# A change to a kernel

A Trainium2 kernel in raw Bass. Each change is traced through the code before it is run; then its result is given, and at the end why.

## The inputs

From the reference program:

~~~python
D_MODEL = 1024
BATCH = 1
SEQ = 256
DEPTH = 2
CHUNK = 64
GDN_HEADS = 4
GDN_DK = 128
GDN_DV = 128
CONV_K = 4
GDN_QK = GDN_HEADS * GDN_DK
GDN_V = GDN_HEADS * GDN_DV
CONV_CH = 2 * GDN_QK + GDN_V
SWA_Q_HEADS = 8
SWA_KV_HEADS = 2
SWA_HEAD_DIM = 64
SWA_Q = SWA_Q_HEADS * SWA_HEAD_DIM
SWA_KV = SWA_KV_HEADS * SWA_HEAD_DIM
WINDOW = 128
WINDOW_CHUNKS = WINDOW // CHUNK
ROT_DIM = SWA_HEAD_DIM // 4
ROPE_THETA = 500000.0
D_FF = 3584
N_EXPERTS = 8
TOP_K = 2
EPS = 1e-6
IN_SPLITS = (GDN_QK, GDN_QK, GDN_V, GDN_V, GDN_HEADS, GDN_HEADS,
             SWA_Q, SWA_KV, SWA_KV, D_MODEL, D_MODEL)
IN_WIDTH = sum(IN_SPLITS)
kernel_name = "hybrid_gdn_swa_moe_block"
~~~

The reference program's inputs, by name, type and shape:

~~~text
x: float32 [1, 256, 1024]
c: float32 [1, 1024]
positions: int32 [1, 256]
ada_w: float32 [2, 1024, 6144]
ada_b: float32 [2, 6144]
norm_mix_w: float32 [2, 1024]
norm_ffn_w: float32 [2, 1024]
w_in: float32 [2, 1024, 4872]
conv_w: float32 [2, 4, 1536]
a_log: float32 [2, 4]
dt_bias: float32 [2, 4]
gdn_norm_w: float32 [2, 128]
sinks: float32 [2, 8]
w_a_out: float32 [2, 512, 1024]
w_b_out: float32 [2, 512, 1024]
w_mix_out: float32 [2, 1024, 1024]
ffn_w_gate: float32 [1, 1024, 3584]
ffn_w_up: float32 [1, 1024, 3584]
ffn_w_down: float32 [1, 3584, 1024]
router_w: float32 [1, 1024, 8]
router_b: float32 [1, 8]
moe_w_gate: float32 [1, 8, 1024, 3584]
moe_w_up: float32 [1, 8, 1024, 3584]
moe_w_down: float32 [1, 8, 3584, 1024]
final_norm_w: float32 [1024]
~~~

## The kernel

This version passes the check below. Parts that the changes do not touch are left out, as marked.

~~~python
import math
from contextlib import ExitStack
import numpy as np
import concourse.bass as bass
from concourse import mybir
F32 = mybir.dt.float32
F32R = mybir.dt.float32r
BF16 = mybir.dt.bfloat16
I32 = mybir.dt.int32
ALU = mybir.AluOpType
ACT = mybir.ActivationFunctionType
AX = mybir.AxisListType
P = 128
# ... lines 14 to 17 left out
def build_program(nc, x, c, positions, ada_w, ada_b, norm_mix_w, norm_ffn_w, w_in, conv_w, a_log,
                  dt_bias, gdn_norm_w, sinks, w_a_out, w_b_out, w_mix_out, ffn_w_gate, ffn_w_up,
                  ffn_w_down, router_w, router_b, moe_w_gate, moe_w_up, moe_w_down, final_norm_w, out):
    D = x.shape[2]
    T = x.shape[1]
    L = ada_w.shape[0]
    KO = D // P
    TB = T // P
    NCH = T // CHUNK
    H = a_log.shape[1]
# ... lines 28 to 32 left out
    F = ffn_w_gate.shape[2]
    E = moe_w_gate.shape[1]
    FC = F // 512
    ROT = DH // 4
    HALF = ROT // 2
# ... lines 38 to 40 left out
    CTAPS = conv_w.shape[1]
# ... lines 42 to 67 left out
        for cc in range(2):
            units.append((("wb", l, cc), True))
        for cc in range(2):
# ... lines 71 to 88 left out
    split_keys = [k for k, pe_ in units if pe_]
    s_of = {k: n for n, k in enumerate(split_keys)}
    U0, S0 = len(units), len(split_keys)
    MU = 6 * FC
    NS_MIX, NS_FFN, NS_MOE = 2, 3, 3
# ... lines 94 to 100 stand in the diff
        free_at.append(last_in[b] + 1 if b in last_in else None)
        last_in[b] = s
    assert not ada1 and U0 % RING == 0 and MU % RING == 0 and S0 % NS_MOE == 0 and MU % NS_MOE == 0
    moe_units = []
    for fc in range(FC):
# ... lines 106 to 114 left out
    def unit_dram(key):
# ... lines 116 to 129 left out
        if kind == "mix":
            cc, kh = key[2:]
# ... lines 132 to 138 left out
    with ctx:
        def sb(name, shape, dt=F32, where=ctx):
            return where.enter_context(nc.sbuf_tensor(name, shape, dt))
        def sem(name):
            return ctx.enter_context(nc.semaphore(name))
        ps = [ctx.enter_context(nc.psum_tensor(f"bank{b}", [P, 512], F32)) for b in range(8)]
# ... lines 145 to 147 left out
        xs = sb("xs", [P, TB, D])
        hT_hi = sb("hT_hi", [P, KO, T], F32R)
        hT_lo = sb("hT_lo", [P, KO, T], F32R)
        ident = sb("ident", [P, P])
# ... lines 152 to 162 left out
        pick = sb("pick", [P, 2 * NQ - 1])
        adac = sb("adac", [P, L, 48])
# ... lines 165 to 174 stand in the diff
        rope = sb("rope", [P, TB, 2, HALF])
        stat = sb("stat", [P, 16])
        ba = sb("ba", [P, TB, 8])
        gb = sb("gb", [P, 6, TB, H])
# ... lines 179 to 187 left out
        work = sb("work", [P, 17152], F32, gm)
        gm.close()
        def wk(at, *shape):
            n = int(np.prod(shape))
            v = work[:, at:at + n]
            if len(shape) == 2:
                return v.rearrange("p (a b) -> p a b", a=shape[0])
            if len(shape) == 3:
# ... lines 196 to 206 stand in the diff
        qkv = wk(0, 16, T)
        qT, kT, vT, zT = (qkv[:, 4 * i:4 * i + 4, :] for i in range(4))
# ... lines 209 to 239 left out
        m_gt = wk(2048, D)
        m_dg = wk(14080, KO, P)
        m_xt = wk(13056, 4, 512)
# ... lines 243 to 246 left out
        f_tmp = sb("f_tmp", [P, KO, T], F32, gf)
# ... lines 248 to 251 left out
        f_gt = sb("f_gt", [P, D], F32, gf)
# ... lines 253 to 256 left out
        e_tmp = sb("e_tmp", [P, KO, T], F32, ge)
        e_acc = sb("e_acc", [P, TB, D], F32, ge)
# ... lines 259 to 265 left out
        e_y = sb("e_y", [P, D], F32, ge)
# ... lines 267 to 269 left out
        e_gt = sb("e_gt", [P, D], F32, ge)
        fw_row = sb("fw_row", [P, D], F32, ge)
        upper = sb("upper", [P, P], F32, ge)
        slots = sb("slots", [P, P], F32, ge)
        lg = sb("lg", [P, 12, TB, E], F32, ge)
        rsm = sb("rsm", [P, 24, E], F32, ge)
# ... lines 276 to 284 left out
        x_in = sem("x_in")
# ... lines 286 to 290 left out
        dve_c = sem("dve_chain")
        act_c = sem("act_chain")
# ... lines 293 to 300 stand in the diff
        ada_sum = sem("ada_rows_in_psum")
        ada_row = sem("ada_rows_ready")
        ada_ps = sem("ada_cols_in_psum")
        ada_s = sem("ada_cols_ready")
        ssq = sem("square_sums")
        rstd_s = sem("rstd_ready")
        xn_s = sem("xn_ready")
        xnT = sem("xn_turned")
# ... lines 309 to 315 stand in the diff
        qkv_s = sem("qkvz_ready")
        sq_s = sem("qk_squares")
# ... lines 318 to 321 left out
        beta_a = sem("beta_args")
# ... lines 323 to 366 left out
        xf_s = sem("channel_mixer_added")
# ... lines 368 to 377 left out
        mix_s = sem("mix_added")
# ... lines 379 to 382 left out
        logit_ps = sem("logits_in_psum")
# ... lines 384 to 409 left out
        for u, (key, _) in enumerate(units):
            level[u % RING] += 16 * (G if key[0] == "wb" else 1)
            landed_at.append(level[u % RING])
        COL_NM, COL_NF, COL_CONV = 0, L * KO, 2 * L * KO
# ... lines 414 to 425 left out
        def _(sp):
            sp.dma_start(xs[:], x[0].rearrange("(b p) d -> p b d", p=P)).then_inc(x_in, 16)
# ... lines 428 to 434 left out
            sp.wait_ge(zeroed, 1)
# ... lines 436 to 439 left out
            sp.dma_start(prm_b[L * 48 + KO:L * 48 + KO + L, :], gdn_norm_w).then_inc(setup_in, 16)
            def load(u):
                key = units[u][0]
                if u >= RING:
                    sp.wait_ge(taken, u - RING + 1)
# ... lines 445 to 452 left out
                else:
                    src, k = unit_dram(key)
                    dst = ring[:, u % RING, :].rearrange("p (k n) -> p k n", k=k)
                    sp.dma_start(dst, src).then_inc(landed[u % RING], 16)
            for u in range(RING):
                load(u)
            for tb in range(TB):
                sp.dma_start(pos_i[:, tb:tb + 1],
                             positions[0, tb * P:(tb + 1) * P].unsqueeze(1)).then_inc(setup_b, 16)
            sp.dma_start(head_rows[:, 0:L * H],
                         a_log.rearrange("l h -> (l h)").partition_broadcast(P)).then_inc(setup_b, 16)
            sp.dma_start(head_rows[:, L * H:2 * L * H],
# ... lines 465 to 475 stand in the diff
                load(u)
            def expert_loads(item, e):
                for n, (kind, fc, half) in enumerate(moe_units):
                    sp.wait_ge(taken, U0 + n - RING + 1 + item * MU)
# ... lines 480 to 491 left out
            sp.wait_ge(route_s, 1)
# ... lines 493 to 497 left out
            sp.dma_start(fw_row[:], final_norm_w.partition_broadcast(P)).then_inc(fin_s, 16)
            sp.wait_ge(out_s, 1)
            sp.dma_start(out[0].rearrange("(b p) d -> p b d", p=P), e_acc[:]).then_inc(stored, 16)
            sp.wait_ge(stored, 16)
        @block.gpsimd
        def _(pool):
            n_chain = [0]
            def link(ins):
                n_chain[0] += 1
                ins.then_inc(pool_c, 1)
                pool.wait_ge(pool_c, n_chain[0])
# ... lines 509 to 524 left out
            pool.tensor_copy(one_c[:], ones[:, 0:1]).then_inc(consts, 1)
# ... lines 526 to 550 left out
            for l in range(L):
                pool.wait_ge(sw_s, 6 * (l + 1))
                cs = [rope[:, :, i, :].unsqueeze(2).to_broadcast([P, TB, 10, HALF]) for i in range(2)]
# ... lines 554 to 560 left out
                pool.tensor_tensor(x2, pr[2], pr[3], ALU.add).then_inc(rot_s, 1)
            pool.wait_ge(mix_s, 4 * L)
# ... lines 563 to 569 left out
        def _(act):
            n_chain = [0]
            def link(ins):
                n_chain[0] += 1
                ins.then_inc(act_c, 1)
                act.wait_ge(act_c, n_chain[0])
            done = [0]
            def hi(n, u_wait, ring_slot, buf, free):
# ... lines 578 to 580 left out
                act.copy(w_hi[buf][:], ring[:, ring_slot, :]).then_inc(hi_ready, 1)
            def ahead(key, by=1):
                upto = min(s_of[key] + by, S0 - 1)
                while done[0] <= upto:
                    s = done[0]
                    u = u_of[split_keys[s]]
                    hi(s, landed_at[u], u % RING, buf_of[s], free_at[s])
                    done[0] += 1
            def product(key, by=1):
                ahead(key, by)
                act.wait_ge(split_used, s_of[key] + 1)
# ... lines 592 to 599 stand in the diff
                act.activation(stat[:, 2:4], stat[:, 0:2], ACT.Sqrt, bias=eps_c[:, 0:1],
                               scale=1.0 / D).then_inc(rstd_s, 1)
            def h_high(m, tmp):
                for kp in range(4):
                    act.wait_ge(hmod, 4 * m + kp + 1)
                    act.copy(hT_hi[:, 2 * kp:2 * kp + 2, :], tmp[:, 2 * kp:2 * kp + 2, :]).then_inc(h_hi_s, 1)
            act.wait_ge(cols_s, 1)
# ... lines 607 to 620 stand in the diff
                def silu_of(j):
                    act.wait_ge(conv_s, 6 * l + j + 1)
# ... lines 623 to 629 left out
                for j in range(6):
# ... lines 631 to 633 left out
                    act.copy(raw[j % 2][:, :, PAD:], ps[j % 2][:].rearrange("p (a b) -> p a b", a=2)).then_inc(raw_s, 1)
# ... lines 635 to 646 left out
                for tb in range(TB):
                    act.copy(a_qk[:, tb, NQH:NQH + G, :],
                             ps[tb][:, 0:P].rearrange("p (g d) -> p g d", g=G)).then_inc(sw_s, 1)
                    act.copy(a_v[:, tb, :], ps[tb][:, P:2 * P]).then_inc(sw_s, 1)
# ... lines 651 to 656 left out
                act.wait_ge(beta_a, l + 1)
# ... lines 658 to 661 left out
                act.activation(gb[:, 4], gb[:, 4], ACT.Ln, bias=one_c[:, 0:1]).then_inc(beta_e, 1)
# ... lines 663 to 669 left out
                act.copy(a_kT, ps[2][:, 0:T]).then_inc(att_a, 1)
# ... lines 671 to 707 left out
                for n in range(4):
                    act.wait_ge(tok_ps, 4 * l + n + 1)
                    dst = (v_tok, k_tok)[n // 2][:, n % 2]
                    act.copy(dst.rearrange("p h d -> p (h d)"), ps[2 + n][:]).then_inc(tok_s, 1)
                for j in range(5):
                    gate(j)
                for n in range(NCH):
# ... lines 715 to 717 left out
                    act.copy(v_new[rows].rearrange("p h d -> p (h d)"), ps[5][rows, :]).then_inc(vn_s, 1)
# ... lines 719 to 734 left out
                ahead(("wa", l, 0), 0)
                act.wait_ge(oaf, l + 1)
                act.copy(oa_hi[:], OT).then_inc(oa_h, 1)
                ahead(("wa", l, 1), 0)
                for cc in range(2):
                    ahead(("mix", l, cc, 0), 0)
# ... lines 741 to 750 stand in the diff
                        if i >= 2:
                            act.wait_ge(fh_s, i - 1)
                        act.activation(f_g[i % 2][:].rearrange("p a b -> p (a b)"), ps[0][:],
                                       ACT.Silu).then_inc(fs_s, 1)
                    def f_high(i):
                        if i >= 2:
                            act.wait_ge(split_used, s_of[("fd", i - 2)] + 1)
                        act.wait_ge(fh_s, i + 1)
                        act.copy(f_hi[i % 2][:], f_h[:]).then_inc(fhh_s, 1)
                    for i in range(2 * FC):
                        f_silu(i)
                        ahead(("fu", i), 2)
                        f_high(i)
# ... lines 764 to 772 stand in the diff
            act.copy(xg_hi[:], e_xf[:]).then_inc(xgh_s, 1)
            act.copy(stat[:, 9:10], one_c[:]).then_inc(ms_s, 1)
            act.wait_ge(route_s, 1)
            n_items = act.value_load(meta[0:1, 0:1], min_val=E, max_val=E + 3)
            def copy_y(i):
                act.wait_ge(cb_ps, 4 * i + 1)
                act.wait_ge(split_used, S0 + MU * i)
                for n in range(2):
                    act.copy(e_y[:, n * 512:(n + 1) * 512], ps[6 + n][:]).then_inc(y_c, 1)
            with act.Fori(0, n_items) as i:
                def split(p):
# ... lines 784 to 786 left out
                    act.copy(w_hi[p % NS_MOE][:], ring[:, p % RING, :]).then_inc(hi_ready, 1)
# ... lines 788 to 790 left out
                for p, (kind, fc, half) in enumerate(moe_units):
                    if p + 2 < MU:
                        split(p + 2)
                    if kind == "g" and half == 1:
                        act.wait_ge(split_used, MU * i + (S0 + p + 1))
                        act.wait_ge(mh_s, FC * i + max(fc, 1))
                        act.activation(e_g[fc % 2][:], ps[2 * (fc % 2)][:], ACT.Silu).then_inc(ms_s, 1)
                    f = turned_after.get(p)
                    if f is not None:
                        act.wait_ge(mt_ps, FC * i + (f + 2))
                        act.wait_ge(split_used, MU * i + (S0 + (mp[("d", f - 2, 1)] + 1 if f >= 2 else 0)))
                        act.copy(h_hi[f % 2][:].rearrange("p a b -> p (a b)"), ps[4][:]).then_inc(mhh_s, 1)
                    if (kind, fc, half) == ("d", FC - 2, 1):
                        act.wait_ge(ga_s, 2 * i + 4)
# ... lines 805 to 812 stand in the diff
                pe.matmul(o, xh, wh, start=start, stop=False)
                pe.matmul(o, xh, wl, start=False, stop=False)
                return pe.matmul(o, xl, wh, start=False, stop=stop)
# ... lines 816 to 819 left out
            def parts(key, k):
                pe.wait_ge(taken, u_of[key] + 1)
# ... lines 822 to 834 left out
            def tokens(tb):
                return slice(tb * P, (tb + 1) * P)
            def turn_x(m, xn):
                pe.wait_ge(xn_s, 2 * m + 2)
                for kp in range(4):
                    for k in range(2):
                        for tb in range(TB):
# ... lines 842 to 851 stand in the diff
                ins.then_inc(split_used, 1)
            def gate_row(n, dg, banks):
# ... lines 854 to 860 left out
            pe.transpose(ps[0][:, 0:P], prm_a, ident[:])
            pe.transpose(ps[0][:, P:2 * P], prm_b, ident[:]).then_inc(prm_t, 1)
            for l in range(L):
                if l == 0:
                    pe.wait_ge(cols_s, 1)
                    for q in range(NQA):
# ... lines 867 to 879 stand in the diff
                if l == 0:
                    pe.wait_ge(ada_s, 1)
# ... lines 882 to 888 stand in the diff
                for kh in range(2):
                    wh, wl = parts(("swq", l, kh), 4)
                    for tb in range(TB):
                        for kk in range(4):
                            ko = 4 * kh + kk
                            ins = by_token(ps[2 + tb][:], hT_hi[:, ko, tokens(tb)], hT_lo[:, ko, tokens(tb)],
# ... lines 895 to 1088 left out
                for kh in range(2):
                    pe.wait_ge(y_s, 2 * l + kh + 1)
                    for cc in range(2):
                        wh, wl = parts(("mix", l, cc, kh), 4)
                        for tb in range(TB):
                            for kk in range(4):
                                ko = 4 * kh + kk
                                ins = by_token(ps[2 * cc + tb][:], hT_hi[:, ko, tokens(tb)], hT_lo[:, ko, tokens(tb)],
                                               wh[:, kk, :], wl[:, kk, :], ko == 0, ko == KO - 1)
# ... lines 1098 to 1104 stand in the diff
                        for tb in range(TB):
                            for hf in range(2):
                                for ft in range(2):
                                    cs = slice(hf * 512, (hf + 1) * 512)
                                    ins = by_token(ps[4 + 2 * tb + hf][:], f_hi[i % 2][:, ft, tokens(tb)],
                                                   f_lo[i % 2][:, ft, tokens(tb)], wh[:, ft, cs], wl[:, ft, cs],
                                                   i == 0 and ft == 0, i == 2 * FC - 1 and ft == 1)
                        ins.then_inc(split_used, 1)
# ... lines 1113 to 1119 stand in the diff
                        if i:
                            f_down(i - 1)
                        if i < NQ:
                            ada_piece(1, i, 3, i == 0, i == NQ - 1)
                        if i == NQ:
                            ada_turn(3, 3)
# ... lines 1126 to 1139 stand in the diff
            pe.matmul(ps[5][:, E:2 * E], ones[:], sel[0], start=True, stop=False).then_inc(cb_ps, 1)
            pe.matmul(ps[5][:, E:2 * E], upper[:], sel[1], start=False, stop=True)
            pe.matmul(ps[5][:, 2 * E:3 * E], ones[:], sel[0], start=True, stop=False)
            pe.matmul(ps[5][:, 2 * E:3 * E], ones[:], sel[1], start=False, stop=True).then_inc(pos_ps, 1)
            pe.wait_ge(route_s, 1)
            n_items = pe.value_load(meta[0:1, 0:1], min_val=E, max_val=E + 3)
            def gather(piece, done):
                pe.wait_ge(ga_s, done)
                for k in range(4):
                    for tb in range(TB):
                        ko = 4 * piece + k
# ... lines 1151 to 1165 left out
            with pe.Fori(0, n_items) as i:
                for p, (kind, fc, half) in enumerate(moe_units):
                    b = p % NS_MOE
                    pe.wait_ge(taken, MU * i + (U0 + p + 1))
                    if kind in "gu":
                        if p == 0:
                            pe.wait_ge(xg_s, i + 1)
                        if half == 0:
                            pe.wait_ge(ms_s if kind == "g" else mh_s, FC * i + max(fc, 1))
                        wh, wl = (w[b][:].rearrange("p (k n) -> p k n", k=4) for w in (w_hi, w_lo))
                        bank = ps[2 * (fc % 2) + (kind == "u")]
                        for kk in range(4):
                            ko = 4 * half + kk
                            ins = by_token(bank[:], xg_hi[:, ko, :], xg_lo[:, ko, :], wh[:, kk, :], wl[:, kk, :],
                                           ko == 0, ko == KO - 1)
                    else:
                        if half == 0:
                            pe.wait_ge(mhl_s, FC * i + (fc + 2))
# ... lines 1184 to 1186 left out
                        for hf in range(2):
                            for ft in range(2):
                                f = 2 * half + ft
                                cs = slice(hf * 512, (hf + 1) * 512)
# ... lines 1191 to 1219 left out
        def _(dve):
            n_chain = [0]
            def mark(ins):
                n_chain[0] += 1
                ins.then_inc(dve_c, 1)
                return n_chain[0]
            def link(ins):
                dve.wait_ge(dve_c, mark(ins))
            def f32(t):
                return t.bitcast(F32)
            def wide(ap, shape, axis):
                return ap.unsqueeze(axis).to_broadcast(shape)
            done = [0]
            def take(u):
                key = units[u][0]
                if key[0] != "ada":
                    s = s_of[key]
                    dve.wait_ge(hi_ready, s + 1)
                    dve.tensor_tensor(w_lo[buf_of[s]][:], ring[:, u % RING, :], f32(w_hi[buf_of[s]][:]),
                                      ALU.subtract).then_inc(taken, 1)
# ... lines 1240 to 1267 left out
            def ahead(key, by=1):
                take_upto(u_of[split_keys[min(s_of[key] + by, S0 - 1)]])
            def product(key, by=1):
                ahead(key, by)
                dve.wait_ge(split_used, s_of[key] + 1)
            def norm(m, xn):
                l, which = divmod(m, 2)
                w_at = (COL_NF if which else COL_NM) + l * KO
                link(dve.scalar_tensor_tensor(wsc[:], adac[:, l, (1 + 3 * which) * KO:(2 + 3 * which) * KO], 1.0,
                                              cols[:, w_at:w_at + KO], ALU.add, ALU.mult))
                dve.wait_ge(rstd_s, m + 1)
                link(dve.reciprocal(stat[:, 4:6], stat[:, 2:4]))
# ... lines 1280 to 1287 stand in the diff
                        ko = 2 * kp + k
                        sh = 3 * which * KO + ko
# ... lines 1290 to 1300 stand in the diff
            def gate_copy(n, gt, banks):
                dve.wait_ge(gt_ps, n)
# ... lines 1303 to 1324 left out
            for cpart in (c1, c2, c3):
                link(dve.scalar_tensor_tensor(ang[:, 0, :], ang[:, 2, :], -cpart, ang[:, 0, :], ALU.mult, ALU.add))
            cosines = ang[:, 0, :].rearrange("p (t k e) -> p t k e", t=TB, k=2)[:, :, 1, :]
# ... lines 1328 to 1338 stand in the diff
                dve.tensor_tensor(adac[:, l, 4 * q0:4 * q1].rearrange("p (q t) -> p q t", t=4),
                                  ps[bank][:, 0:48].rearrange("p (t q) -> p q t", t=4)[:, q0:q1],
                                  cols[:, COL_AB + 48 * l + 4 * q0:COL_AB + 48 * l + 4 * q1]
                                  .rearrange("p (q t) -> p q t", t=4), ALU.add).then_inc(ada_s, 1)
            take_upto(u_of[("ada", 0, NQA - 1, 1)])
            for l in range(L):
                if l == 0:
                    ada_columns(1, 0, 0, 0, NQA)
                    dve.wait_ge(ada_s, 1)
# ... lines 1348 to 1364 stand in the diff
                    at = [0, 0]
                    for tap in range(CTAPS):
                        for t in range(2):
                            cc = COL_CONV + l * CTAPS * 12 + tap * 12 + 2 * j + t
# ... lines 1369 to 1371 left out
                            else:
                                dve.wait_ge(dve_c, at[t])
# ... lines 1374 to 1398 left out
                def evacuate(tb):
                    keys, per = P * (tb + 1), 4 // (tb + 1)
                    am, sm = (am0, am1)[tb], smax[:, tb]
                    for n in range(NQH // per):
                        t = T_SCORE[tb] + n
                        dve.wait_ge(att_ps, NTASK * l + t + 1)
                        dve.scalar_tensor_tensor(a_s[tb][:, n * per:(n + 1) * per, :],
                                                 ps[t % 4][:].rearrange("p (h k) -> p h k", h=per), float(DH) ** -0.5,
                                                 wide(am[:], [P, per, keys], 1), ALU.mult, ALU.add).then_inc(att_d, 1)
# ... lines 1408 to 1469 left out
                for lev in range(1, 6):
# ... lines 1471 to 1478 left out
                    for tb in range(TB):
# ... lines 1480 to 1484 left out
                        dve.tensor_tensor(XT[:, heads, :], XT[:, heads, :],
                                          ps[2 + tb][:].rearrange("p (h c) -> p h c", h=H),
                                          ALU.subtract).then_inc(xx_s, 1)
                for n in range(NCH):
                    tb, par = divmod(n, 2)
                    rows = slice(par * CHUNK, (par + 1) * CHUNK)
                    if n:
                        dve.wait_ge(ks_ps, 3 * l + n)
                        dve.tensor_tensor(resid[rows].rearrange("p h d -> p (h d)"),
                                          v_tok[rows, tb].rearrange("p h d -> p (h d)"), ps[4][rows, :],
                                          ALU.subtract).then_inc(res_s, 1)
# ... lines 1496 to 1528 left out
                dve.tensor_tensor(oa_lo[:], OT, f32(oa_hi[:]), ALU.subtract).then_inc(oa_s, 1)
# ... lines 1530 to 1532 left out
                for cc in range(2):
# ... lines 1534 to 1536 left out
                    gated(0, cc, ((6, 7), (4, 5))[cc], y_tmp)
                    dve.wait_ge(yb_s, 4 * l + 3 + cc)
                    dve.tensor_tensor(y_sum[:, half, :], y_sum[:, half, :], y_tmp, ALU.add).then_inc(y_sum_s, 1)
                    ahead(("mix", l, cc, 0), 0)
                    dve.wait_ge(y_hi_s, 2 * l + cc + 1)
# ... lines 1542 to 1554 stand in the diff
                    modulate(1, f_tmp)
                    for i in range(2 * FC):
                        ahead(("fg", i), 2)
                        dve.wait_ge(fs_s, i + 1)
                        product(("fu", i), 2)
# ... lines 1560 to 1564 left out
                        dve.tensor_tensor(f_lo[i % 2][:], f_h[:], f32(f_hi[i % 2][:]), ALU.subtract).then_inc(fhl_s, 1)
                        if i == NQ:
# ... lines 1567 to 1573 stand in the diff
                            cs = slice(hf * 512, (hf + 1) * 512)
                            ins = dve.tensor_tensor(f_xn[:, tb, cs], ps[4 + 2 * tb + hf][:], f_gt[:, cs], ALU.mult)
# ... lines 1576 to 1593 stand in the diff
                link(dve.tensor_tensor(lg[:, 1], lg[:, 1], wide(rsm[:, 0, :], by_tok, 1), ALU.mult))
                link(dve.tensor_reduce(lg[:, 10, :, 0:1], lg[:, 1], AX.X, ALU.max))
# ... lines 1596 to 1600 left out
            dve.tensor_tensor(lg[:, 6], lg[:, 2], lg[:, 4], ALU.add).then_inc(sel_s, 1)
            dve.tensor_tensor(lg[:, 8, :, 0:1], top2, top1, ALU.subtract).then_inc(lg_s, 1)
# ... lines 1603 to 1647 left out
            def gathered(piece, n):
                dve.wait_ge(ga_ps, n)
                for k in range(4):
                    ko = 4 * piece + k
# ... lines 1652 to 1654 left out
            def gathered_low(n):
                dve.wait_ge(xgh_s, n)
                dve.tensor_tensor(xg_lo[:], e_xf[:], f32(xg_hi[:]), ALU.subtract).then_inc(xg_s, 1)
            def combined(i, k):
                tb, hf = divmod(k, 2)
                cs = slice(hf * 512, (hf + 1) * 512)
                dve.wait_ge(cb_ps, 4 * i + (k + 2))
                dve.tensor_tensor(e_acc[:, tb, cs], e_acc[:, tb, cs], ps[5][:], ALU.add).then_inc(cb_s, 1)
            for n, started in enumerate((mh_s, mhl_s, cb_s)):
                dve.memset(stat[:, 10 + n:11 + n], 0.0).then_inc(started, 1)
# ... lines 1665 to 1670 left out
            with dve.Fori(0, n_items) as i:
                def low(p):
                    dve.wait_ge(hi_ready, MU * i + (S0 + p + 1))
                    dve.tensor_tensor(w_lo[p % NS_MOE][:], ring[:, p % RING, :], f32(w_hi[p % NS_MOE][:]),
                                      ALU.subtract).then_inc(taken, 1)
                low(0)
                low(1)
                for p, (kind, fc, half) in enumerate(moe_units):
# ... lines 1679 to 1687 left out
                    if kind == "u" and half == 1:
                        dve.wait_ge(ms_s, FC * i + (fc + 2))
                        dve.wait_ge(split_used, MU * i + (S0 + p + 1))
                        dve.wait_ge(mt_ps, FC * i + max(fc, 1))
# ... lines 1692 to 1694 left out
                    if f is not None:
                        dve.wait_ge(mhh_s, FC * i + (f + 1))
                        dve.tensor_tensor(h_lo[f % 2][:].rearrange("p a b -> p (a b)"), ps[4][:],
                                          f32(h_hi[f % 2][:]).rearrange("p a b -> p (a b)"),
                                          ALU.subtract).then_inc(mhl_s, 1)
# ... lines 1700 to 1706 left out
                    if (kind, fc, half) == ("d", FC - 2, 1):
                        gathered_low(i + 2)
            for k in range(4):
                combined(n_items, k)
            dve.wait_ge(xg_s, n_items + 1)
# ... lines 1712 to 1720 stand in the diff
            for tb in range(TB):
                ins = dve.scalar_tensor_tensor(e_acc[:, tb, :], xs[:, tb, :], stat[:, 4 + tb:5 + tb], fw_row[:],
# ... lines 1723 to 1727 left out
def kernel(**inputs):
# ... lines 1729 to 1732 left out
    for name in INPUTS:
        a = np.ascontiguousarray(inputs[name])
        arrays[f"in_{name}_dram"] = a
        args.append(nc.dram_tensor(f"in_{name}_dram", a.shape, mybir.dt.from_np(a.dtype),
                                   kind="ExternalInput").ap())
    shape = tuple(inputs["x"].shape)
    args.append(nc.dram_tensor("out_dram", shape, F32, kind="ExternalOutput").ap())
# ... lines 1740 to 1742 left out
~~~

## The check

Each version is built for the chip and then run in the instruction-level simulator with its race detector on. The run must end, and the outputs must be finite and agree with the reference within bounds. A version can fail by a data race, a semaphore race, a deadlock, NaN or inf, wrong values, a read of memory that it has not written, or a refusal by the build. The simulator fills memory that was never written with NaN and refuses most reads of bytes that still belong to an earlier tile.

## Change 1, to the kernel above

~~~diff
--- before.py
+++ after.py
@@ -94,7 +94,9 @@
     buf_of, free_at, last_in, n_ffn = [], [], {}, 0
     for s, k in enumerate(split_keys):
         if k[0] in ("fg", "fu", "fd"):
-            b, n_ffn = n_ffn % NS_FFN, n_ffn + 1
+            if n_ffn == 0:
+                last_in[2] = split_keys.index(("wa", 0, 1))
+            b, n_ffn = (2 - n_ffn) % NS_FFN, n_ffn + 1
         else:
             b = s % NS_MIX
         buf_of.append(b)
@@ -165,10 +167,8 @@
         wsc = sb("wsc", [P, KO])
         eps_c = sb("eps_c", [P, 1])
         one_c = sb("one_c", [P, 1])
-        ba_hi = sb("ba_hi", [P, L, KO, 8], F32R)
-        ba_lo = sb("ba_lo", [P, L, KO, 8], F32R)
-        rw_hi = sb("rw_hi", [P, KO, E], F32R)
-        rw_lo = sb("rw_lo", [P, KO, E], F32R)
+        w_ba = sb("w_ba", [P, L, KO, 2 * H])
+        w_router = sb("w_router", [P, KO, E])
         head_rows = sb("head_rows", [P, 3 * L * H])
         sink_rows = sb("sink_rows", [P, L, NQH])
         rb_row = sb("rb_row", [P, E])
@@ -196,11 +196,10 @@
                 return v.rearrange("p (a b c) -> p a b c", a=shape[0], b=shape[1])
             return v
         m_xn = wk(0, TB, D)
-        m_tmp = wk(4096, KO, T)
+        m_tmp = wk(8192, KO, T)
+        ba_rows = wk(10240, T)
         prm_a = wk(14400, P)
         prm_b = wk(14528, P)
-        ba_raw = wk(14656, L * KO * 8)
-        rw_raw = wk(14784, KO * E)
         pos_i = wk(14848, 2 * TB)[:, 0:TB].bitcast(I32)
         ang = wk(14860, 6, TB * 2 * HALF)
         invf = wk(15060, 2 * HALF)
@@ -293,8 +292,6 @@
         prm_t = sem("params_turned")
         cols_s = sem("cols_ready")
         csil = sem("c_silu_ready")
-        small_hi = sem("small_hi")
-        small_lo = sem("small_lo")
         rope_pre = sem("rope_angles")
         rope_s = sem("rope_ready")
         ada_used = sem("ada_acc_used")
@@ -309,7 +306,10 @@
         hmod = sem("h_modulated")
         h_hi_s = sem("h_hi_ready")
         h_s = sem("h_ready")
+        bar_ps = sem("ba_rows_in_psum")
+        bar_s = sem("ba_rows_ready")
         ba_ps = sem("ba_in_psum")
+        lgr_s = sem("logit_rows_ready")
         ba_s = sem("ba_copied")
         raw_s = sem("raw_ready")
         conv_s = sem("conv_done")
@@ -465,11 +465,11 @@
                          dt_bias.rearrange("l h -> (l h)").partition_broadcast(P)).then_inc(setup_b, 16)
             sp.dma_start(sink_rows[:].rearrange("p l h -> p (l h)"),
                          sinks.rearrange("l h -> (l h)").partition_broadcast(P)).then_inc(setup_b, 16)
-            sp.dma_start(ba_raw.rearrange("p (l k n) -> p l k n", l=L, k=KO)[:, 0],
+            sp.dma_start(w_ba[:, 0],
                          k_rows(w_in[0, :, C_BA:C_BA + 8])).then_inc(setup_b, 16)
-            sp.dma_start(ba_raw.rearrange("p (l k n) -> p l k n", l=L, k=KO)[:, 1],
+            sp.dma_start(w_ba[:, 1],
                          k_rows(w_in[1, :, C_BA:C_BA + 8])).then_inc(setup_b, 16)
-            sp.dma_start(rw_raw.rearrange("p (k n) -> p k n", k=KO),
+            sp.dma_start(w_router[:],
                          k_rows(router_w[0])).then_inc(setup_b, 16)
             sp.dma_start(rb_row[:], router_b[0].partition_broadcast(P)).then_inc(setup_b, 16)
             for u in range(RING, U0):
@@ -592,8 +592,10 @@
             def ada_copy(n, bank):
                 act.wait_ge(ada_sum, n)
                 act.copy(ada_rows[0:NQ, :], ps[bank][0:NQ, :]).then_inc(ada_row, 1)
-            def norm(m, tmp):
+            def norm(m, tmp, ready):
+                act.activation(stat[:, 15:16], one_c[:], ACT.Sqrt)
                 for tb in range(TB):
+                    act.wait_ge(*ready[tb])
                     act.activation(tmp[:, tb * 4:(tb + 1) * 4, :].rearrange("p a b -> p (a b)"), xs[:, tb, :],
                                    ACT.Square, accum_out=stat[:, tb:tb + 1]).then_inc(ssq, 1)
                 act.wait_ge(ssq, 2 * m + 2)
@@ -607,14 +609,8 @@
             act.activation(c_silu[:], cols[:, COL_C:COL_C + KO], ACT.Silu).then_inc(csil, 1)
             act.wait_ge(rope_pre, 1)
             act.activation(rope[:].rearrange("p t k e -> p (t k e)"), ang[:, 5, :], ACT.Sin).then_inc(rope_s, 1)
-            act.copy(ba_hi[:].rearrange("p l k n -> p (l k n)"), ba_raw).then_inc(small_hi, 1)
-            act.copy(rw_hi[:].rearrange("p k n -> p (k n)"), rw_raw).then_inc(small_hi, 1)
             for l in range(L):
-                if l == 0:
-                    act.wait_ge(x_in, 16)
-                else:
-                    act.wait_ge(xf_s, 1)
-                norm(2 * l, m_tmp)
+                norm(2 * l, f_tmp if l else m_tmp, [(xf_s, tb + 1) if l else (x_in, 16) for tb in range(TB)])
                 if l == 0:
                     ada_copy(1, 0)
                 h_high(2 * l, m_tmp)
@@ -741,10 +737,8 @@
                     act.wait_ge(y_sum_s, 2 * l + cc + 1)
                     act.copy(hT_hi[:, 4 * cc:4 * cc + 4, :], y_sum[:, 4 * cc:4 * cc + 4, :]).then_inc(y_hi_s, 1)
                 ahead(("mix", l, 1, 1), 1)
-                act.wait_ge(mix_s, 4 * (l + 1))
                 if l == 0:
-                    ahead(("fg", 0), 1)
-                    norm(1, f_tmp)
+                    norm(1, f_tmp, [(mix_s, 3 + tb) for tb in range(TB)])
                     h_high(1, f_tmp)
                     def f_silu(i):
                         product(("fg", i), 2)
@@ -764,9 +758,7 @@
                         if i == NQ:
                             ada_copy(3, 3)
                     ahead(("qkvz", 1, 0), 0)
-            act.wait_ge(mix_s, 4 * L)
-            norm(3, e_tmp)
-            h_high(3, e_tmp)
+            norm(3, e_tmp, [(mix_s, 4 * L - 1 + tb) for tb in range(TB)])
             act.wait_ge(lg_s, 1)
             act.activation(lg[:, 8, :, 0:1], lg[:, 8, :, 0:1], ACT.Exp).then_inc(lge_s, 1)
             act.wait_ge(ga_s, 2)
@@ -805,8 +797,7 @@
                         act.wait_ge(split_used, MU * i + (S0 + mp[("u", FC - 1, 1)] + 1))
                         act.copy(xg_hi[:], e_xf[:]).then_inc(xgh_s, 1)
             copy_y(n_items)
-            act.wait_ge(xf_s, 2)
-            norm(4, e_tmp)
+            norm(4, e_tmp, [(xf_s, TB + tb + 1) for tb in range(TB)])
         @block.tensor
         def _(pe):
             def by_token(o, xh, xl, wh, wl, start, stop):
@@ -842,10 +833,12 @@
                             ins = pe.transpose(ps[4 + kp][:, k * T + tb * P:k * T + (tb + 1) * P],
                                                xn[:, tb, (2 * kp + k) * P:(2 * kp + k + 1) * P], ident[:])
                     ins.then_inc(xnT, 1)
-            def two_blocks(key, bank):
+            def two_blocks(key, bank, m=None):
                 wh, wl = parts(key, KO)
                 for t in range(2):
                     for ko in range(KO):
+                        if m is not None and t == 0 and ko % 2 == 0:
+                            pe.wait_ge(h_s, 4 * m + ko // 2 + 1)
                         ins = by_channel(ps[bank][:, t * T:(t + 1) * T], wh[:, ko, t * P:(t + 1) * P],
                                          wl[:, ko, t * P:(t + 1) * P], hT_hi[:, ko, :], hT_lo[:, ko, :],
                                          ko == 0, ko == KO - 1)
@@ -867,13 +860,11 @@
                         ada_piece(0, q, 0, q == 0, q == NQA - 1)
                     ada_turn(1, 0)
                 turn_x(2 * l, m_xn)
-                pe.wait_ge(h_s, 4 * (2 * l) + 4)
-                pe.wait_ge(small_lo, 2)
-                for tb in range(TB):
+                def narrow(w, bank):
                     for ko in range(KO):
-                        ins = by_token(ps[2][:, 8 * tb:8 * tb + 8], hT_hi[:, ko, tokens(tb)], hT_lo[:, ko, tokens(tb)],
-                                       ba_hi[:, l, ko, :], ba_lo[:, l, ko, :], ko == 0, ko == KO - 1)
-                ins.then_inc(ba_ps, 1)
+                        ins = pe.matmul(ps[bank][0:2 * H, 0:T], w[:, ko, :], m_tmp[:, ko, :],
+                                        start=ko == 0, stop=ko == KO - 1)
+                    ins.then_inc(bar_ps, 1)
                 def l2(j):
                     pe.wait_ge(sq_s, 4 * l + j + 1)
                     pe.matmul(ps[4 + j][:], ones[:], sq[j % 2], start=True, stop=True).then_inc(l2_ps, 1)
@@ -882,7 +873,15 @@
                 for j in range(8):
                     if j >= 2:
                         pe.wait_ge(raw_s, 6 * l + min(j - 1, 6))
-                    two_blocks(("qkvz", l, j), j % 2)
+                    two_blocks(("qkvz", l, j), j % 2, None if j else 2 * l)
+                    if j == 0:
+                        narrow(w_ba[:, l], 2)
+                    if j == 1:
+                        pe.wait_ge(bar_s, l + 1)
+                        for tb in range(TB):
+                            ins = pe.transpose(ps[2][:, 8 * tb:8 * tb + 8], ba_rows[0:2 * H, tokens(tb)],
+                                               ident[0:2 * H, 0:2 * H])
+                        ins.then_inc(ba_ps, 1)
                     if 3 <= j < 7:
                         l2(j - 3)
                 pe.wait_ge(ba_s, l + 1)
@@ -1098,7 +1097,6 @@
                         ins.then_inc(split_used, 1)
                 if l == 0:
                     turn_x(1, f_xn)
-                    pe.wait_ge(h_s, 8)
                     def f_down(i):
                         wh, wl = parts(("fd", i), 2)
                         pe.wait_ge(fhl_s, i + 1)
@@ -1113,7 +1111,7 @@
                     for i in range(2 * FC):
                         if i:
                             pe.wait_ge(fs_s, i)
-                        two_blocks(("fg", i), 0)
+                        two_blocks(("fg", i), 0, None if i else 1)
                         if i:
                             pe.wait_ge(fh_s, i)
                         two_blocks(("fu", i), 1)
@@ -1126,14 +1124,17 @@
                     f_down(2 * FC - 1)
                     gate_row(2, f_dg, (2, 3))
             turn_x(3, e_xn)
-            pe.wait_ge(h_s, 16)
-            for tb in range(TB):
-                for ko in range(KO):
-                    ins = by_token(ps[2][:, E * tb:E * (tb + 1)], hT_hi[:, ko, tokens(tb)], hT_lo[:, ko, tokens(tb)],
-                                   rw_hi[:, ko, :], rw_lo[:, ko, :], ko == 0, ko == KO - 1)
-            ins.then_inc(logit_ps, 1)
             pe.wait_ge(upper_s, 1)
             pe.matmul(ps[3][:, 0:P], ones[:], upper[:], start=True, stop=True).then_inc(logit_ps, 1)
+            for ko in range(KO):
+                if ko % 2 == 0:
+                    pe.wait_ge(hmod, 4 * 3 + ko // 2 + 1)
+                ins = pe.matmul(ps[2][0:E, 0:T], w_router[:, ko, :], e_tmp[:, ko, :], start=ko == 0, stop=ko == KO - 1)
+            ins.then_inc(logit_ps, 1)
+            pe.wait_ge(lgr_s, 1)
+            for tb in range(TB):
+                ins = pe.transpose(ps[2][:, E * tb:E * (tb + 1)], e_y[0:E, tokens(tb)], ident[0:E, 0:E])
+            ins.then_inc(logit_ps, 1)
             pe.wait_ge(sel_s, 1)
             sel = [lg[:, 6, tb, :] for tb in range(TB)]
             pe.matmul(ps[5][:, 0:E], upper[:], sel[0], start=True, stop=True).then_inc(mt_ps, 1)
@@ -1280,8 +1281,13 @@
                 for tb in range(TB):
                     dve.tensor_scalar(xn[:, tb, :], xs[:, tb, :], stat[:, 4 + tb:5 + tb], None,
                                       ALU.mult).then_inc(xn_s, 1)
-            def modulate(m, tmp):
+            def modulate(m, tmp, parts=True):
                 l, which = divmod(m, 2)
+                def low(kp):
+                    dve.wait_ge(h_hi_s, 4 * m + kp + 1)
+                    two = slice(2 * kp, 2 * kp + 2)
+                    dve.tensor_tensor(hT_lo[:, two, :], tmp[:, two, :], f32(hT_hi[:, two, :]),
+                                      ALU.subtract).then_inc(h_s, 1)
                 for kp in range(4):
                     dve.wait_ge(xnT, 4 * m + kp + 1)
                     for k in range(2):
@@ -1290,11 +1296,10 @@
                         ins = dve.tensor_scalar(tmp[:, ko, :], ps[4 + kp][:, k * T:(k + 1) * T], wsc[:, ko:ko + 1],
                                                 adac[:, l, sh:sh + 1], ALU.mult, ALU.add)
                     ins.then_inc(hmod, 1)
-                for kp in range(4):
-                    dve.wait_ge(h_hi_s, 4 * m + kp + 1)
-                    two = slice(2 * kp, 2 * kp + 2)
-                    dve.tensor_tensor(hT_lo[:, two, :], tmp[:, two, :], f32(hT_hi[:, two, :]),
-                                      ALU.subtract).then_inc(h_s, 1)
+                    if kp and parts:
+                        low(kp - 1)
+                if parts:
+                    low(3)
             def gate_diag(n, l, v, dg):
                 dve.tensor_tensor(dg, wide(ident[:], [P, KO, P], 1),
                                   wide(adac[:, l, v * KO:(v + 1) * KO], [P, KO, P], 2), ALU.mult).then_inc(gtd_s, 1)
@@ -1328,11 +1333,6 @@
             link(dve.tensor_scalar(cosines, cosines, math.pi / 2, None, ALU.add))
             dve.tensor_scalar(ang[:, 5, :], ang[:, 0, :], 3.1415925, -3.1415925, ALU.min,
                               ALU.max).then_inc(rope_pre, 1)
-            dve.wait_ge(small_hi, 2)
-            dve.tensor_tensor(ba_lo[:].rearrange("p l k n -> p (l k n)"), ba_raw,
-                              f32(ba_hi[:]).rearrange("p l k n -> p (l k n)"), ALU.subtract).then_inc(small_lo, 1)
-            dve.tensor_tensor(rw_lo[:].rearrange("p k n -> p (k n)"), rw_raw,
-                              f32(rw_hi[:]).rearrange("p k n -> p (k n)"), ALU.subtract).then_inc(small_lo, 1)
             dve.wait_ge(csil, 1)
             def ada_columns(n, l, bank, q0, q1):
                 dve.wait_ge(ada_ps, n)
@@ -1348,17 +1348,21 @@
                 norm(2 * l, m_xn)
                 modulate(2 * l, m_tmp)
                 ahead(("qkvz", l, 0), 1)
-                dve.wait_ge(h_s, 8 * l + 4)
                 dve.memset(raw[0][:, :, 0:PAD], 0.0)
                 link(dve.memset(raw[1][:, :, 0:PAD], 0.0))
-                dve.wait_ge(ba_ps, l + 1)
-                dve.tensor_copy(ba[:].rearrange("p t n -> p (t n)"), ps[2][:, 0:16]).then_inc(ba_s, 1)
-                dve.wait_ge(ba_s, l + 1)
-                link(dve.tensor_tensor(gb[:, 2], ba[:, :, H:2 * H],
-                                       wide(head_rows[:, (L + l) * H:(L + l + 1) * H], [P, TB, H], 1), ALU.add))
-                dve.scalar_tensor_tensor(gb[:, 3], gb[:, 2], -1.0, gb[:, 2], ALU.mult, ALU.max).then_inc(beta_a, 1)
                 for j in range(6):
                     ahead(("qkvz", l, j), 1)
+                    if j == 0:
+                        dve.wait_ge(bar_ps, l + 1)
+                        dve.tensor_copy(ba_rows[0:2 * H, :], ps[2][0:2 * H, 0:T]).then_inc(bar_s, 1)
+                    if j == 2:
+                        dve.wait_ge(ba_ps, l + 1)
+                        dve.tensor_copy(ba[:].rearrange("p t n -> p (t n)"), ps[2][:, 0:16]).then_inc(ba_s, 1)
+                        dve.wait_ge(ba_s, l + 1)
+                        link(dve.tensor_tensor(gb[:, 2], ba[:, :, H:2 * H],
+                                               wide(head_rows[:, (L + l) * H:(L + l + 1) * H], [P, TB, H], 1), ALU.add))
+                        dve.scalar_tensor_tensor(gb[:, 3], gb[:, 2], -1.0, gb[:, 2], ALU.mult,
+                                                 ALU.max).then_inc(beta_a, 1)
                     dve.wait_ge(raw_s, 6 * l + j + 1)
                     if j >= 2:
                         dve.wait_ge(qkv_s, 8 * l + j - 1)
@@ -1542,13 +1546,18 @@
                     dve.tensor_tensor(hT_lo[:, half, :], y_sum[:, half, :], f32(hT_hi[:, half, :]),
                                       ALU.subtract).then_inc(y_s, 1)
                 for cc in range(2):
-                    product(("mix", l, cc, 1), 1)
+                    product(("mix", l, cc, 1), 1 - cc)
                     cs = slice(cc * 512, (cc + 1) * 512)
+                    at = []
                     for tb in range(TB):
-                        ins = dve.tensor_tensor(m_xt[:, 2 * cc + tb, :], ps[2 * cc + tb][:], m_gt[:, cs], ALU.mult)
-                    link(ins)
+                        at.append(mark(dve.tensor_tensor(m_xt[:, 2 * cc + tb, :], ps[2 * cc + tb][:], m_gt[:, cs],
+                                                         ALU.mult)))
                     for tb in range(TB):
-                        dve.tensor_tensor(xs[:, tb, cs], xs[:, tb, cs], m_xt[:, 2 * cc + tb, :], ALU.add).then_inc(mix_s, 1)
+                        dve.wait_ge(dve_c, at[tb])
+                        dve.tensor_tensor(xs[:, tb, cs], xs[:, tb, cs], m_xt[:, 2 * cc + tb, :],
+                                          ALU.add).then_inc(mix_s, 1)
+                if l == 0:
+                    ahead(("fg", 0), 0)
                 dve.wait_ge(mix_s, 4 * (l + 1))
                 if l == 0:
                     norm(1, f_xn)
@@ -1567,7 +1576,7 @@
                             ada_columns(3, 1, 3, 0, NQ)
                             dve.wait_ge(ada_s, 3)
                             gate_diag(2, 0, 5, f_dg[:])
-                    product(("fd", 2 * FC - 1), 1)
+                    product(("fd", 2 * FC - 1), 0)
                     gate_copy(2, f_gt, (2, 3))
                     for tb in range(TB):
                         for hf in range(2):
@@ -1576,18 +1585,20 @@
                             if hf == 1:
                                 link(ins)
                         ins = dve.tensor_tensor(xs[:, tb, :], xs[:, tb, :], f_xn[:, tb, :], ALU.add)
-                        if tb == TB - 1:
-                            ins.then_inc(xf_s, 1)
-                    dve.wait_ge(xf_s, 1)
+                        ins.then_inc(xf_s, 1)
+                    ahead(("qkvz", 1, 0), 0)
+                    dve.wait_ge(xf_s, TB)
             norm(3, e_xn)
-            modulate(3, e_tmp)
+            modulate(3, e_tmp, False)
             by_tok = [P, TB, E]
             dve.wait_ge(logit_ps, 1)
+            dve.tensor_copy(slots[:], ps[3][:, 0:P])
+            link(dve.tensor_scalar(rsm[:, 0, :], ps[3][:, 0:E], -1.0, float(E), ALU.mult, ALU.add))
+            dve.wait_ge(logit_ps, 2)
+            dve.tensor_copy(e_y[0:E, 0:T], ps[2][0:E, 0:T]).then_inc(lgr_s, 1)
+            dve.wait_ge(logit_ps, 3)
             link(dve.tensor_tensor(lg[:, 0], ps[2][:, 0:TB * E].rearrange("p (t e) -> p t e", t=TB),
                                    wide(rb_row[:], by_tok, 1), ALU.add))
-            dve.wait_ge(logit_ps, 2)
-            link(dve.tensor_copy(slots[:], ps[3][:, 0:P]))
-            link(dve.tensor_scalar(rsm[:, 0, :], slots[:, 0:E], -1.0, float(E), ALU.mult, ALU.add))
             def first_max(src, top, dst):
                 link(dve.tensor_reduce(top, src, AX.X, ALU.max))
                 link(dve.tensor_tensor(lg[:, 1], src, top.to_broadcast(by_tok), ALU.is_equal))
@@ -1712,9 +1723,11 @@
             gate_diag(4, 1, 5, e_xf[:])
             gate_copy(4, e_gt, (0, 1))
             dve.wait_ge(cb_s, 4 * n_items + 5)
-            link(dve.tensor_tensor(e_acc[:], e_acc[:], wide(e_gt[:], [P, TB, D], 1), ALU.mult))
-            dve.tensor_tensor(xs[:], xs[:], e_acc[:], ALU.add).then_inc(xf_s, 1)
-            dve.wait_ge(xf_s, 2)
+            at = [mark(dve.tensor_tensor(e_acc[:, tb, :], e_acc[:, tb, :], e_gt[:], ALU.mult)) for tb in range(TB)]
+            for tb in range(TB):
+                dve.wait_ge(dve_c, at[tb])
+                dve.tensor_tensor(xs[:, tb, :], xs[:, tb, :], e_acc[:, tb, :], ALU.add).then_inc(xf_s, 1)
+            dve.wait_ge(xf_s, 2 * TB)
             dve.wait_ge(rstd_s, 5)
             link(dve.reciprocal(stat[:, 4:6], stat[:, 2:4]))
             dve.wait_ge(fin_s, 16)
~~~

### Trace

1. Hunks in order.
- FFN weight buffers become `(2 - n_ffn) % NS_FFN`, with `last_in[2]` seeded by `("wa", 0, 1)`.
- `ba_hi/lo`, `rw_hi/lo` give way to fp32 `w_ba`, `w_router`.
- `m_tmp` moves to work words 8192..10239, `ba_rows` takes 10240..10495; the raw staging areas go.
- `small_hi/lo` go; `bar_ps`, `bar_s`, `lgr_s` come.
- SP loads directly into the new tensors.
- ACT `norm` takes a wait per tb, and a dummy Sqrt writes `stat[:,15:16]`.
- PE projects narrow weights into bank 2 as rows, then transposes. `h_s` waits go into `two_blocks`.
- Router logits take the same route through `e_y`; `logit_ps` now counts to 3.
- DVE interleaves `low`, delays the ba work, makes each mix add wait for its own product and splits `xf_s` per tb.

2. FFN buffers. n=0,1,2,3 give 2,1,0,2; n=41 gives (-39)%3=0. Within the FFN, three successive units still use three distinct buffers, and unit n+3 waits for unit n through `free_at`. fg0 in buffer 2 waits for split_used of wa(0,1)+1. fu0 in buffer 1 and fg1 in buffer 0 wait for the last mix keys that had those buffers. The allocation of buffer 2 is in left-out lines, so what it shares memory with cannot be read; the seed names wa(0,1) as the last earlier use.

3. Can the new tail of the FFN deadlock? fd13 sits in buffer 0 and qkvz(1,0) uses s%2. If that is 0, ACT's `ahead(("qkvz", 1, 0), 0)` waits for fd13's split_used. PE needs fd13 taken and fhl_s 14. DVE gives both before its `product(("fd", 13), 0)` wait, and takes qkvz(1,0) only after the xs adds. ACT reached hi(fd13) inside the loop by `ahead(("fu", 13), 2)`. The chain has no cycle.

4. Mix boundary. DVE `product(("mix", 0, 1, 1), 0)` needs only that unit, then `ahead(("fg", 0), 0)` needs hi of fg0. ACT issues that one in `ahead(("mix", l, 1, 1), 1)` before `norm(1)`. The removed `ahead(("fg", 0), 1)` is covered by `product(("fg", 0), 2)` in `f_silu(0)`, and DVE asks for fu0 and fg1 only after modulate. That holds.

5. Per-tb mix adds. For cc=0 mix_s becomes 1, 2; for cc=1 it becomes 3 after tb0 and 4 after tb1. ACT reads xs[:,0] at 3 and xs[:,1] at 4; layer 1 uses 7 and 8. Both halves of tb0 are written by 3. Each add waits for its product by `dve.wait_ge(dve_c, at[tb])`. ACT's early scratch write to `f_tmp` or `e_tmp` meets at most DVE's last add, which reads m_xt words 14592..15103. The two products reading `m_gt` precede the tb0 add on DVE's strict FIFO. The overlay address of f_tmp is not printed; it stands early in its group, which places it far below that range unless the left-out lines hold much before it.

6. Layer 1 norm. ACT writes squares in f_tmp at xf_s 1 and 2, while DVE may work on f_xn[:,1] and f_gt, other tensors of the same group. DVE writes m_xn only after `dve.wait_ge(rstd_s, m + 1)`, hence after the squares. m_tmp writes come later still. The count works: two FFN increments, then 3 and 4 for `norm(4)`, and DVE waits 2*TB=4.

7. The dummy Sqrt reads one_c. For m=0 it follows `act.wait_ge(rope_pre, 1)`, and DVE's rope work comes after its wait on Pool's `consts`. The exact consts threshold is left out; eps_c rests on the same chain. stat has 16 columns, so 15 is in bounds; printed uses are 0..6 and 9..12.

8. Interleaved modulate. After hmod for kp, DVE waits h_hi_s 4m+kp for part kp-1. ACT has that hmod already: for m=2 the values run 9..12. No cycle. Part 3 closes with `low(3)`. PE's first block waits h_s 4m+1..4m+4 at ko 0,2,4,6 in t=0; t=1 inherits all four. Its `parts` wait needs taken, given after modulate at l=0 and before norm at l=1. DVE does not wait on PE between these except for xnT, signalled earlier.

9. Narrow projection. Is w_ba landed for PE? The old ACT copy of ba_raw directly followed `rope_pre`, so the setup_b loads were ordered before that point, and PE's h_s wait follows DVE's rope_pre work. m_tmp is ordered by h_s, which follows hmod. Operands: lhsT [128,8], rhs [128,256], output [8,256] fp32, half of bank 2; legal. start only at ko 0.

10. Bank 2 handshakes at l=0: PE bar_ps=1; DVE, at j=0, has qkvz 0 and 1 taken, copies and gives bar_s=1; PE runs qkvz 1, waits bar_s, transposes [8,128] to [128,8] twice, ba_ps=1; DVE at j=2 copies and gives ba_s; PE waits ba_s after its loop before using bank 2 again. PE's j=2 needs raw_s 1, from ACT, which does not need ba. DVE at j=2 needs qkvz 3, whose buffer frees with qkvz 1, before the transposes. At l=1 every `bar_ps`, `bar_s`, `ba_ps` and `ba_s` value is one higher. No deadlock.

11. Do conv scratches overlap m_tmp or ba_rows? DVE's first conv write follows bar_ps, so the matmul has read m_tmp. Silu outputs reach words below 4096. The addresses of raw, the accumulators and sq are left out; raw's padding memset and ACT's first raw copy can run beside narrow, so those places decide, and they cannot be read.

12. Router. PE: ones@upper in bank 3 gives 1; DVE finishes hmod 13..16 without waiting on PE beyond xnT, copies slots and rsm; logits in bank 2 give 2; DVE copies to e_y, lgr_s; transposes give 3; DVE reads. Each e_y byte read, rows 0..7 and columns 0..255, was written. The unlinked slots copy precedes a linked instruction on the same FIFO, whose completion covers it. hT_hi/lo for m=3 have no printed reader left, and the h_hi_s and h_s waits above 12 are gone. w_router is ordered as w_ba is.

13. Final section. Two marked products, then adds waiting at[0], at[1]; e_acc is rewritten after rstd_s 5. The adds are read by ACT at xf_s 3 and 4. The Trainium skill's PSUM page asks for guarding by bank and quadrant; banks 2 and 3 are guarded by lgr_s, bar_s and ba_s.

14. Weighing. No printed line gives a cycle, a wrong count or an unordered pair. The riskiest new access is PE's read of m_tmp and ba_rows beside the conv pipeline; `dve.wait_ge(bar_ps, l + 1)` closes the DVE side of m_tmp, while unseen scratch addresses remain. The next risk is buffer 2's early use, guarded by the seeded free_at. The forecast is a pass, with a race as the main alternative.

Verdict before the run: it passes the check (chance of passing: 77 in 100).

### Result

The version passed the check.

## Why change 1 passed

A near version failed with a data race:

~~~text
RaceCondition: Single-core race (core 0)
WRITE(work) without proper synchronization with prior op READ(f_gt) which is DVE instruction #520, but this WRITE is only synchronized with DVE instructions through #518.
Prior Instruction I-9313 : DVE TensorTensor out=[dt.float32@f_xn_set+1536:[[2048, 128], [1, 512]]] in=[dt.float32@bank7_set:[[512, 128], [1, 512]], dt.float32@f_gt_set+512:[[1024, 128], [1, 512]]] op=AluOpType.mult  update:S[dve_chain]++1
[cut]
~~~

From that version to this one:

~~~diff
--- before.py
+++ after.py
@@ -611,5 +611,5 @@
             act.activation(rope[:].rearrange("p t k e -> p (t k e)"), ang[:, 5, :], ACT.Sin).then_inc(rope_s, 1)
             for l in range(L):
-                norm(2 * l, m_tmp, [(xf_s, tb + 1) if l else (x_in, 16) for tb in range(TB)])
+                norm(2 * l, f_tmp if l else m_tmp, [(xf_s, tb + 1) if l else (x_in, 16) for tb in range(TB)])
                 if l == 0:
                     ada_copy(1, 0)
~~~

The easiest place to break was the layer 1 norm. Each FFN `xs` add now gives `ins.then_inc(xf_s, 1)`, so ACT starts squaring `xs[:, 0, :]` at `xf_s` 1. DVE still has the tb=1 products to run, and they read `f_gt[:, cs]` and write `f_xn`. The scratch ACT writes there must therefore lie apart from both.

The passing call is `norm(2 * l, f_tmp if l else m_tmp, ...)`. `f_tmp` is allocated in the same group `gf` as `f_gt`, as a tensor of its own.

The near version passed `m_tmp`, a view of `work` at word 8192. The message names WRITE(work) against READ(f_gt). The prior instruction has output `f_xn` +1536, input bank7 and `f_gt` +512, which is tb=1, hf=1. The write was synchronised only through #518 and the read is #520. By the printed order, #518 is likely the tb=0 add that gives `xf_s` 1, and the writer is likely ACT's first Square; the message does not print it.

Later writes of `m_xn` and `m_tmp` come from DVE itself, after `dve.wait_ge(rstd_s, m + 1)`.

The rule comes from the message: a write needs an order after the last read of the same bytes. The overlap of `f_gt` with `work` is shown by the message, since the base of `gf` is not printed.

On a chip. No chip run of this version is shown, and a pass in the simulator leaves that open.

The trace in hindsight. The forecast was right. Step 6 decided it: "ACT writes squares in f_tmp at xf_s 1 and 2, while DVE may work on f_xn[:,1] and f_gt, other tensors of the same group."

Step 7 is false in "printed uses are 0..6 and 9..12": the printed columns are 0..5 and 9..12.

Step 13 is false in "banks 2 and 3 are guarded by lgr_s, bar_s and ba_s" for bank 3: the `bar_s` and `ba_s` handshakes concern bank 2. DVE's bank 3 reads wait for `logit_ps` 1, and `lgr_s` follows them.

Step 14 ranked PE's `m_tmp` read first; the near run points to ACT's scratch.

Steps 2, 5, 7 and 11 rested on left-out lines. For this simulator run the pass settles the conv scratch and buffer 2 doubts.

To carry over. When one completion signal is split per block so that another engine starts earlier, check that engine's scratch writes, aliases included, against every operand the later blocks still read.
